# A change to a kernel

A Trainium2 kernel in Tile. Each change is traced through the code before it is run; then its result is given, and at the end why.

## The inputs

From the reference program:

~~~python
D_MODEL = 1024
BATCH = 1
SEQ = 1024
DEPTH = 1
DEC_BATCH = 8
DEC_SEQ = 8
PAST_LEN = 4096
PAGE_SIZE = 128
LRU_WIDTH = D_MODEL
LRU_BLOCKS = 16
LRU_BLOCK = LRU_WIDTH // LRU_BLOCKS
CONV_WIDTH = 4
LRU_C = 8.0
N_HEADS = 16
N_KV_HEADS = 4
HEAD_DIM = 64
GROUP = N_HEADS // N_KV_HEADS
Q_WIDTH = N_HEADS * HEAD_DIM
KV_WIDTH = N_KV_HEADS * HEAD_DIM
WINDOW = 128
ATTN_BLOCK = 128
PEER_HEADS = 8
N_KEYS = 128
N_EXPERTS = N_KEYS * N_KEYS
KEY_DIM = 128
PEER_TOPK = 16
N_ACTIVE = PEER_HEADS * PEER_TOPK
PEER_CHUNK = 128
IN_SPLITS = (LRU_WIDTH, LRU_WIDTH, Q_WIDTH, KV_WIDTH, KV_WIDTH, D_MODEL, D_MODEL)
IN_COLS = LRU_WIDTH * 2 + Q_WIDTH + KV_WIDTH * 2 + D_MODEL * 2
EPS = 1e-6
NEG_INF = -1e30
kernel_name = 'griffin_swa_sink_peer_hybrid_step'
~~~

The reference program's inputs, by name, type and shape:

~~~text
x_prompt: float32 [1, 1024, 1024]
x_sample: float32 [8, 8, 1024]
cache_conv: float32 [1, 8, 3, 1024]
state_lru: float32 [1, 8, 1024]
cache_k: float32 [1, 8, 128, 4, 64]
cache_v: float32 [1, 8, 128, 4, 64]
norm1_g: float32 [1, 1024]
w_in: float32 [1, 1024, 5632]
conv_w: float32 [1, 4, 1024]
conv_b: float32 [1, 1024]
rg_w_a: float32 [1, 16, 64, 64]
rg_b_a: float32 [1, 1024]
rg_w_x: float32 [1, 16, 64, 64]
rg_b_x: float32 [1, 1024]
rg_lambda: float32 [1, 1024]
q_norm_g: float32 [1, 64]
k_norm_g: float32 [1, 64]
attn_sinks: float32 [1, 16]
w_branch_lru: float32 [1, 1024, 1024]
w_branch_attn: float32 [1, 1024, 1024]
w_out: float32 [1, 1024, 1024]
norm2_g: float32 [1, 1024]
peer_w_query: float32 [1, 1024, 2048]
peer_sub_keys: float32 [1, 8, 2, 128, 128]
expert_u: float32 [1, 16384, 1024]
expert_v: float32 [1, 16384, 1024]
~~~

## The kernel

This version passes the check below. Parts that the changes do not touch are left out, as marked.

~~~python
import itertools
import numpy as np
from contextlib import ExitStack, nullcontext
import concourse.bass as bass
import concourse.tile as tile
from concourse import mybir
F32 = mybir.dt.float32
F32R = mybir.dt.float32r
BF16 = mybir.dt.bfloat16
I32 = mybir.dt.int32
U32 = mybir.dt.uint32
AF = mybir.ActivationFunctionType
ALU = mybir.AluOpType
AX = mybir.AxisListType
PSUM = bass.MemoryType.PSUM
DRAM = bass.MemoryType.DRAM
P = 128
D = 1024
KD = D // P
SEQ = 1024
NB_S = 8
T_S = 8
NS = NB_S * T_S
NH = 16
NKV = 4
HD = 64
WIN = 128
PH = 8
TOPK = 16
NSLOT = PH * TOPK
EPS = 1e-6
NEG = -1e30
FMIN = -3.4e38
PAIRS = [(a, b) for a in range(16) for b in range(16) if (a + 1) * (b + 1) <= 16]
NCAND = len(PAIRS)
SLOPES = [float(np.float32(2.0) ** np.float32(-8.0 * (h + 1) / NH)) for h in range(NH)]
BLOCKS = [(0, 256, True), (256, 640, False), (640, 1024, False)]
NTOT = SEQ + NS
NA = 384
ND = NTOT - NA
ROW0 = [sum(b - a + (NS if s else 0) for a, b, s in BLOCKS[:n]) for n in range(len(BLOCKS))]
GRP = 3
PACE = 120
N4 = 4
N1 = 11
NW = 3
NR = 3
GBL = 1
PAUSE = 17
PG1 = (5, 5, 4, 5, 2, 2, 0, 0)
PG2 = (6, 6, 5, 1, 2, 4, 2, 2)
LATE = 3
VJ = 1
EARLY = (4, 0)
ORDER = (4, 0, 1, 2, 3)
AT = 2304 + NKV * 512
CH = 32
def f32(ap):
    return ap.bitcast(F32)
class Kern:
    def __init__(self, ctx, tc, i, o):
        self.ctx, self.tc, self.nc, self.i, self.o = ctx, tc, tc.nc, i, o
        nc = self.nc
        cst = ctx.enter_context(tc.tile_pool(name="cst", bufs=1))
        self.dr = ctx.enter_context(tc.tile_pool(name="dr", bufs=1, space=DRAM))
        self.ident = cst.tile([P, P], F32, name="ident")
        nc.sync.dma_start(self.ident, i["c_ident"])
        self.iota = cst.tile([P, NCAND], F32, name="iota")
        self.hres_d = self.dr.tile([NTOT, D], F32, name="hres_d")
        self.g_d = self.dr.tile([ND // CH, P, P, CH], F32, name="g_d")
        self.kcar_d = self.dr.tile([P, NKV, P], F32, name="kcar_d")
        self.sT_d = self.dr.tile([P, 3, ND], F32, name="sT_d")
        self.xn2h_d = self.dr.tile([P, KD, ND], F32, name="xn2h_d")
        self.xn2l_d = self.dr.tile([P, KD, ND], F32, name="xn2l_d")
        self.xn2n_d = self.dr.tile([NA, D], F32, name="xn2n_d")
    def setup(self, c):
        tc, nc, i = self.tc, self.nc, self.i
        iota = self.s1([P, P], "iota")
        nc.sync.dma_start(iota, i["c_iota"])
        nc.vector.tensor_copy(self.iota, iota[:, 0:NCAND])
        self.iota4 = c.tile([P, P, 4], BF16, name="iota4")
        nc.vector.tensor_copy(self.iota4, iota.unsqueeze(2).to_broadcast([P, P, 4]))
        self.distP = c.tile([P, 2 * P], F32, name="distP")
        nc.sync.dma_start(self.distP, i["c_dist"])
        self.vt = c.tile([P, KD, 8], F32, name="vt")
        nc.sync.dma_start(self.vt, i["vecs"])
        self.sp2 = c.tile([P, KD], F32, name="sp2")
        lam = self.vt[:, :, 7]
        e = c.tile([P, KD], F32, name="e")
        w = c.tile([P, KD], F32, name="w")
        w2 = c.tile([P, KD], F32, name="w2")
        acc = c.tile([P, KD], F32, name="acc")
        nc.vector.tensor_scalar(e, lam, -1.0, None, op0=ALU.mult)
        nc.vector.tensor_tensor(e, e, lam, op=ALU.min)
        nc.scalar.activation(e, e, AF.Exp)
        nc.vector.tensor_scalar(w, e, 2.0, None, op0=ALU.add)
        nc.vector.reciprocal(w, w)
        nc.vector.tensor_tensor(w, w, e, op=ALU.mult)
        nc.vector.tensor_tensor(w2, w, w, op=ALU.mult)
        nc.vector.memset(acc, 1.0 / 17.0)
        for d in range(15, 0, -2):
            nc.vector.tensor_tensor(acc, acc, w2, op=ALU.mult)
            nc.vector.tensor_scalar(acc, acc, 1.0 / d, None, op0=ALU.add)
        nc.vector.tensor_tensor(acc, acc, w, op=ALU.mult)
        nc.vector.tensor_scalar(e, lam, -1.0, 0.0, op0=ALU.mult, op1=ALU.max)
        nc.vector.scalar_tensor_tensor(acc, acc, 2.0, e, op0=ALU.mult, op1=ALU.add)
        nc.vector.tensor_scalar(self.sp2, acc, 2.0, None, op0=ALU.mult)
        self.sm4 = c.tile([P, KD], F32, name="sm4")
        nc.vector.tensor_scalar(self.sm4, acc, -4.0, None, op0=ALU.mult)
        self.hb = c.tile([P, KD, 2], F32, name="hb")
        nc.vector.tensor_scalar(self.hb, self.vt[:, :, 5:7], 0.5, None, op0=ALU.mult)
        self.qg = c.tile([P, 1], F32, name="qg")
# ... lines 113 to 115 left out
        self.kg = c.tile([P, HD], F32, name="kg")
        nc.sync.dma_start(self.kg, i["k_norm_g"].partition_broadcast(P))
        self.snk = c.tile([P, NH], F32, name="snk")
        nc.sync.dma_start(self.snk, i["attn_sinks"].partition_broadcast(P))
        self.vcar = c.tile([P, NKV, P], F32, name="vcar")
        self.ccar = c.tile([P, KD, 3], F32, name="ccar")
        self.hcar = c.tile([P, KD], F32, name="hcar")
        nc.vector.memset(self.ccar, 0.0)
        nc.vector.memset(self.hcar, 0.0)
    def split(self, hi, lo, src, lo_eng=None):
        nc = self.nc
        nc.scalar.copy(hi, src)
        return (lo_eng or nc.vector).tensor_tensor(lo, src, f32(hi), op=ALU.subtract)
    def s4(self, shape, nm):
        return self.sp.tile(shape, F32, tag="s4", name=nm, bufs=N4)
    def s1(self, shape, nm):
        return self.sp.tile(shape, F32, tag="s1", name=nm, bufs=N1)
    def mm(self):
        return self.pp.tile([P, 512], F32, tag="mm", name="mm", bufs=3)
    def tr(self, shape=(P, 4, P)):
        return self.pp.tile(list(shape), F32, tag="tr", name="tr", bufs=3)
    def mm3(self, ps, terms, first=True, last=True):
        nc = self.nc
        n = len(terms)
        for j, (lh, ll, rh, rl) in enumerate(terms):
            nc.tensor.matmul(ps, lh, rh, start=first and j == 0, stop=False)
            nc.tensor.matmul(ps, lh, rl, start=False, stop=False)
            nc.tensor.matmul(ps, ll, rh, start=False, stop=last and j == n - 1)
    def rsqrt(self, y, v, nm):
        nc = self.nc
        shp = list(v.shape)
        t = self.sp.tile(shp, F32, tag="rs_t" + nm, name="rs_t" + nm, bufs=2)
        vh = self.sp.tile(shp, F32, tag="rs_v" + nm, name="rs_v" + nm, bufs=2)
        nc.vector.tensor_scalar(t.bitcast(I32), v.bitcast(I32), 1, None, op0=ALU.arith_shift_right)
        nc.vector.tensor_scalar(y.bitcast(I32), t.bitcast(I32), -1.0, float(0x5F3759DF), op0=ALU.mult, op1=ALU.add)
        nc.vector.tensor_scalar(vh, v, -0.5, None, op0=ALU.mult)
        for _ in range(3):
            nc.vector.tensor_tensor(t, y, y, op=ALU.mult)
            nc.vector.tensor_tensor(t, t, vh, op=ALU.mult)
            nc.vector.scalar_tensor_tensor(y, t, 1.5, y, op0=ALU.add, op1=ALU.mult)
    def load_c(self, src, c0):
        nc, sp = self.nc, self.sp
        hi = sp.tile([P, KD, P], F32R, tag="whi", name="whi", bufs=NW)
        lo = sp.tile([P, KD, P], F32R, tag="wlo", name="wlo", bufs=NW)
        raw = sp.tile([P, KD, P], F32, tag="wraw", name="wraw", bufs=NR)
        nc.sync.dma_start(raw, src.rearrange("(k p) c -> p k c", p=P)[:, :, c0:c0 + P])
        self.split(hi, lo, raw, nc.gpsimd)
        return hi, lo
    def load_n(self, src, c0):
        nc, sp = self.nc, self.sp
        out = []
        for h in range(2):
            hi = sp.tile([P, 4, 256], F32R, tag="whi", name="whi", bufs=NW)
            lo = sp.tile([P, 4, 256], F32R, tag="wlo", name="wlo", bufs=NW)
            raw = sp.tile([P, 4, 256], F32, tag="wraw", name="wraw", bufs=NR)
            self.wdma = nc.sync.dma_start(raw, src.rearrange("(k p) c -> p k c", p=P)[:, 4 * h:4 * h + 4, c0:c0 + 256])
            self.split(hi, lo, raw, nc.gpsimd)
            out.append((hi, lo))
        return out
    def proj_c(self, src, c0, xh, xl, n):
        wh, wl = self.load_c(src, c0)
        ps = self.mm()
        self.mm3(ps[:, 0:n], [(wh[:, k], wl[:, k], xh[:, k, 0:n], xl[:, k, 0:n]) for k in range(KD)])
        return ps[:, 0:n]
    def proj_n(self, w, xh, xl, c0, r):
        ps = self.mm()
        c = slice(c0, c0 + r)
        self.mm3(ps[0:r, 0:256], [(xh[:, k, c], xl[:, k, c], w[k // 4][0][:, k % 4, :], w[k // 4][1][:, k % 4, :]) for k in range(KD)])
        return ps[0:r, 0:256]
    def norm_T(self, src, r, gb, xh, xl, c0, keep=None):
        nc = self.nc
        ss = self.sp.tile([P, 1], F32, tag="nss", name="nss", bufs=2)
        y = self.sp.tile([P, 1], F32, tag="nsy", name="nsy", bufs=2)
# ... lines 189 to 201 left out
    def geom(self, bi):
        p0, p1, smp = BLOCKS[bi]
        nP = p1 - p0
        tiles = [(t * P, P) for t in range(nP // P)] + ([(nP, NS)] if smp else [])
        return p0, p1, smp, nP, nP + (NS if smp else 0), tiles
    def src_rows(self, bi, t):
        p0, p1, smp, nP, n, tiles = self.geom(bi)
        c0, r = tiles[t]
        return self.i["x_sample"] if c0 == nP else self.i["x_prompt"][p0 + c0:p0 + c0 + r, :]
    def norm1(self, bi):
        nc, i = self.nc, self.i
        p0, p1, smp, nP, n, tiles = self.geom(bi)
        xh = self.bp.tile([P, KD, n], F32R, tag="xh", name="xh")
        xl = self.bp.tile([P, KD, n], F32R, tag="xl", name="xl")
        gb = self.s4([P, D], "gb")
        nc.sync.dma_start(gb, i["norm1_g"].partition_broadcast(P))
        for t, (c0, r) in enumerate(tiles):
            xt = self.sp.tile([P, D], F32, tag="sb", name="xt", bufs=6) if bi == 0 else self.s4([P, D], "xt")
            nc.sync.dma_start(xt[0:r], self.src_rows(bi, t))
            self.norm_T(xt[0:r], r, gb, xh, xl, c0)
        return xh, xl
    def trunk(self, bi, x, raw, bg):
        tc, nc, i, o, bp = self.tc, self.nc, self.i, self.o, self.bp
        p0, p1, smp, nP, n, tiles = self.geom(bi)
        TT = len(tiles)
        r0 = ROW0[bi]
        xh, xl = x
        self.pg = PG2 if bi == len(BLOCKS) - 1 else PG1
        ah = bp.tile([P, KD, n], F32R, tag="bh", name="ah")
        al = bp.tile([P, KD, n], F32R, tag="bl", name="al")
        self.attention(bi, xh, xl, ah, al, raw, bg)
        mg = bp.tile([P, KD, n], F32, tag="big", name="mg")
# ... lines 234 to 244 left out
        lh = bp.tile([P, KD, n], F32R, tag="bh", name="lh")
        ll = bp.tile([P, KD, n], F32R, tag="bl", name="ll")
        self.otag = "s4"
        self.lru(bi, n, nP, xh, xl, lh, ll, bg)
        self.otag = "sb"
# ... lines 250 to 257 left out
        gh = bp.tile([P, KD, n], F32R, tag="bh", name="gh")
        gl = bp.tile([P, KD, n], F32R, tag="bl", name="gl")
# ... lines 260 to 263 left out
        hr = bp.tile([P, TT, D], F32, tag="big", name="hr")
        for t, (c0, r) in enumerate(tiles):
# ... lines 266 to 273 left out
        for t, (c0, r) in enumerate(tiles):
            nc.sync.dma_start(self.hres_d[r0 + c0:r0 + c0 + r, :], hr[0:r, t, :])
        yh = bp.tile([P, KD, n], F32R, tag="bh", name="yh")
        yl = bp.tile([P, KD, n], F32R, tag="bl", name="yl")
        gb = self.s4([P, D], "gb")
        nc.sync.dma_start(gb, i["norm2_g"].partition_broadcast(P))
        for t, (c0, r) in enumerate(tiles):
# ... lines 281 to 293 left out
    def qkv(self, bi, c, xh, xl, put=None):
        w = self.load_n(self.i["w_in"], 2048 + c * 256)
        out = []
        for t, (c0, r) in enumerate(self.geom(bi)[5]):
            ps = self.proj_n(w, xh, xl, c0, r)
            out.append(put(t, r) if put else self.s1([P, 256], "raw"))
            if c < 5:
                self.nc.scalar.copy(out[t][0:r], ps)
            else:
                self.nc.scalar.copy(out[t], ps.rearrange("p (k d) -> p k d", d=HD).unsqueeze(2).to_broadcast([r, NKV, 2, HD]))
        return out
    def attention(self, bi, xh, xl, ah, al, raw, bg):
        tc, nc, i, o, sp = self.tc, self.nc, self.i, self.o, self.sp
        p0, p1, smp, nP, n, tiles = self.geom(bi)
        NT = nP // P
        TT = len(tiles)
        last = p1 == SEQ
        KC = P + n
        at = sp.tile([P, AT], F32, tag="at", name="at", bufs=1)
# ... lines 313 to 315 left out
        qn = self.bp.tile([P, TT, D], F32, tag="big", name="qn")
        if bi > 0:
            nc.sync.dma_start(kT[:, :, 0:P], self.kcar_d)
        for c in ORDER:
            dst = [qn[:, t, c * 256:(c + 1) * 256] if c < 4 else kn[:, t, :] for t in range(TT)]
            src = raw.get(c) or self.qkv(bi, c, xh, xl, lambda t, r: dst[t])
            ss = sp.tile([P, TT, 4], F32, tag="ss", name="ss", bufs=2)
            rs = sp.tile([P, TT, 4], F32, tag="rs", name="rs", bufs=2)
            if smp:
                nc.vector.memset(ss, 1.0)
            for t, (c0, r) in enumerate(tiles):
                sq = self.s4([P, 256], "sq")
                nc.scalar.activation(sq[0:r], src[t][0:r], AF.Square)
                nc.vector.tensor_reduce(ss[0:r, t], sq[0:r].rearrange("p (h d) -> p h d", d=HD), axis=AX.X, op=ALU.add)
            nc.vector.tensor_scalar(ss, ss, 1.0 / HD, EPS, op0=ALU.mult, op1=ALU.add)
            self.rsqrt(rs, ss, "k")
            for t, (c0, r) in enumerate(tiles):
                h3 = lambda x: x[0:r].rearrange("p (h d) -> p h d", d=HD)
                s3 = h3(dst[t])
                nc.vector.tensor_tensor(s3, h3(src[t]), rs[0:r, t].unsqueeze(2).to_broadcast([r, 4, HD]), op=ALU.mult)
                if c < 4:
                    continue
                nc.vector.tensor_tensor(s3, s3, self.kg[0:r].unsqueeze(1).to_broadcast([r, NKV, HD]), op=ALU.mult)
                kd = self.s4([P, NKV, 2, HD], "kd")
                nc.scalar.copy(kd[0:r], s3.unsqueeze(2).to_broadcast([r, NKV, 2, HD]))
                pt = self.tr()
                for j in range(NKV):
                    nc.tensor.transpose(pt[:, j, 0:r], kd[0:r, j].rearrange("p a d -> p (a d)"), self.ident[0:r, 0:r])
                nc.scalar.copy(kT[:, :, P + c0:P + c0 + r], pt[:, :, 0:r])
            bg(self.pg[6])
        if last:
            nc.sync.dma_start(o["k_prompt"], kn[:, NT - 1, :])
        def scores(t, j, qT):
            c0 = t * P
            first = bi == 0 and t == 0
            b0 = P if first else 0
            S = 2 * P - b0
            sb = sp.tile([P, 4, 256], F32, tag="sb", name="sb", bufs=6)
            for par in range(2):
                pss = self.mm().rearrange("p (g s) -> p g s", s=256)
                pr = slice(par * HD, par * HD + HD)
                for g2 in range(2):
                    nc.tensor.matmul(pss[:, g2, 0:S], qT[pr, 2 * j + g2, :], kT[pr, j, c0 + b0:c0 + 2 * P], start=True, stop=True)
                for g2 in range(2):
                    g = 2 * g2 + par
                    nc.vector.scalar_tensor_tensor(sb[:, g, 0:S], self.distP[:, b0:], -SLOPES[4 * j + g],
                                                   pss[:, g2, 0:S], op0=ALU.mult, op1=ALU.add)
            sm = sp.tile([P, 4, 4], F32, tag="sm", name="sm", bufs=3)
            m4, z4, e4, nm = (sm[:, x, :] for x in range(4))
            sk = self.snk[:, 4 * j:4 * j + 4]
            nc.vector.tensor_reduce(m4, sb[:, :, 0:S], axis=AX.X, op=ALU.max)
            nc.vector.tensor_tensor(m4, m4, sk, op=ALU.max)
            nc.vector.tensor_scalar(nm, m4, -1.0, None, op0=ALU.mult)
            nc.vector.tensor_tensor(e4, sk, m4, op=ALU.subtract)
            for g in range(4):
                nc.scalar.activation(sb[:, g, 0:S], sb[:, g, 0:S], AF.Exp, bias=nm[:, g:g + 1], accum_out=z4[:, g:g + 1])
            nc.scalar.activation(e4, e4, AF.Exp)
            nc.vector.tensor_tensor(z4, z4, e4, op=ALU.add)
            nc.vector.reciprocal(z4, z4)
            nc.gpsimd.tensor_tensor(sb[:, :, 0:S], sb[:, :, 0:S], z4.unsqueeze(2).to_broadcast([P, 4, S]), op=ALU.mult)
            return sb
        def weigh(t, j, sb):
            c0 = t * P
            first = bi == 0 and t == 0
            ks = [1] if first else [0, 1]
            pT = self.s4([P, 2, 4, P], "pT")
            for u in ks:
                pt = self.tr()
                off = 0 if first else u * P
                for g in range(4):
                    nc.tensor.transpose(pt[:, g, :], sb[:, g, off:off + P], self.ident)
                nc.scalar.copy(pT[:, u], pt)
            pso = self.pp.tile([P, 512], F32, tag="po", name="pso", bufs=2)
            for u in ks:
                if u == 1:
                    v = vd[:, t, j]
                else:
                    v = vd[:, t - 1, j] if t > 0 else self.vcar[:, j, :].rearrange("p (a d) -> p a d", a=2)
                nc.tensor.matmul(pso, v.rearrange("p a d -> p (a d)"),
                                 pT[:, u].rearrange("p g q -> p (g q)"), start=(u == ks[0]), stop=(u == 1))
            po = pso.rearrange("p (g q) -> p g q", q=P)
            for par in range(2):
                pp = slice(par * HD, (par + 1) * HD)
                self.split(ah[pp, 2 * j:2 * j + 2, c0:c0 + P], al[pp, 2 * j:2 * j + 2, c0:c0 + P], po[pp, par::2, :])
        sbt = self.smp_scores(nP, NT, qn, kn, vd, kT) if smp else None
        late = []
        for t in range(NT):
            qT = sp.tile([P, KD, P], F32, tag="sb", name="qT", bufs=6)
            for h in range(2):
                pt = self.tr()
                for k in range(4):
                    c = (h * 4 + k) * P
                    nc.tensor.transpose(pt[:, k, :], qn[:, t, c:c + P], self.ident)
                nc.scalar.activation(qT[:, 4 * h:4 * h + 4, :], pt, AF.Copy, scale=self.qg[:, 0:1])
            for j in range(NKV):
                late.append((t, j, scores(t, j, qT)))
                bg(self.pg[7])
                if t == 0 and j == (1 if smp else VJ):
                    self.qkv(bi, 5, xh, xl, lambda t, r: vd[0:r, t])
                if len(late) > (1 if smp else LATE) and (t or j >= VJ):
                    weigh(*late.pop(0))
        for u in late:
            weigh(*u)
        if last:
            nc.sync.dma_start(o["v_prompt"].rearrange("s (k d) -> s k d", d=HD), vd[:, NT - 1, :, 0, :])
        else:
            nc.sync.dma_start(self.kcar_d, kT[:, :, nP:P + nP])
            nc.scalar.copy(self.vcar, vd[:, NT - 1].rearrange("p k a d -> p k (a d)"))
        if smp:
            with tc.issue_after(self.wdma.ins):
                self.smp_caches(NT, kn, vd)
            self.smp_weigh(nP, NT, vd, sbt, ah, al)
    def smp_scores(self, nP, t, qn, kn, vd, kT):
        nc, i, o, sp = self.nc, self.i, self.o, self.sp
        NSK = WIN + NS
        snk = sp.tile([P, 1], F32, tag="snks", name="snks", bufs=1)
# ... lines 432 to 440 left out
        sbt = [sp.tile([P, 4, NSK], F32, tag="sb", name="sbs", bufs=6) for _ in range(2)]
# ... lines 442 to 456 left out
        sm = sp.tile([P, 4, NB_S], F32, tag="sms", name="sms", bufs=1)
# ... lines 458 to 465 left out
        nc.scalar.activation(e8, nm8, AF.Exp, bias=snk[:, 0:1])
# ... lines 467 to 471 left out
    def smp_caches(self, t, kn, vd):
        nc, i, o = self.nc, self.i, self.o
        for nm, src in (("k", kn[0:NS, t, :]), ("v", None)):
            dst = o[nm + "_sample"]
            nc.sync.dma_start(dst[:, 0:WIN - T_S, :], i["cache_" + nm][:, T_S:, :])
            if nm == "k":
                nc.sync.dma_start(dst[:, WIN - T_S:, :], src)
            else:
                nc.sync.dma_start(dst[:, WIN - T_S:, :].rearrange("b t (k d) -> b t k d", d=HD), vd[0:NS, t, :, 0, :])
    def smp_weigh(self, nP, t, vd, sbt, ah, al):
        nc, i, sp = self.nc, self.i, self.sp
# ... lines 483 to 489 left out
        for b in range(NB_S):
# ... lines 491 to 493 left out
            if b % 2 == 0:
                cvs.append(sp.tile([P, 2, NKV, 2, HD], F32, tag="sb", name="cv", bufs=6))
                nc.sync.dma_start(cvs[-1], i["cache_vv"][b:b + 2].rearrange("b s k a d -> s b k a d"))
        for j in range(NKV):
            pso = self.pp.tile([P, 512], F32, tag="po", name="pso", bufs=2)[:, 0:NB_S * 4 * T_S]
# ... lines 499 to 510 left out
    def lru(self, bi, n, nP, xh, xl, lh, ll, bg):
        nc, i, o = self.nc, self.i, self.o
        smp = n > nP
        sp = self.sp
# ... lines 515 to 517 left out
        if smp:
# ... lines 519 to 521 left out
            ccT = sp.tile([P, KD, 32], F32, tag="ccT", name="ccT", bufs=1)
# ... lines 523 to 527 left out
        st = sp.tile([P, KD, 36], F32, tag="st", name="st", bufs=1) if smp or last else None
        vt = self.vt
        def front(k):
# ... lines 531 to 540 left out
            if smp:
                xs = sp.tile([P, NB_S, 3 + T_S], F32, tag="xs", name="xs", bufs=2)
# ... lines 543 to 551 left out
        def gelu(k):
            ps = self.proj_c(i["w_in"], 1024 + k * P, xh, xl, n)
            ge = self.s1([P, n], "ge")
            nc.scalar.activation(ge, ps, AF.Gelu_apprx_tanh)
            return ge
        def gates(k, xc, A, U, Y):
# ... lines 558 to 562 left out
            T = self.s1([P, n], "T")
# ... lines 564 to 573 left out
        def scan(c, A, U, Y, ges):
            nc.scalar.activation(Y, Y, AF.Sqrt, scale=0.25)
            nc.vector.tensor_tensor(U, U, Y, op=ALU.mult)
            for m in range(2):
                k = 2 * c + m
                if smp:
                    av = A[:, m, nP:n].rearrange("p (b t) -> p b t", t=T_S)[:, :, 0]
                    uv = U[:, m, nP:n].rearrange("p (b t) -> p b t", t=T_S)[:, :, 0]
                    hv = sp.tile([P, NB_S], F32, tag="hvs", name="hvs", bufs=2)
# ... lines 583 to 597 left out
        for c in range(6):
# ... lines 599 to 602 left out
            if 1 <= c <= 4:
                ge[c - 1] = [gelu(2 * (c - 1) + m) for m in range(2)]
                au[c - 1] = [sp.tile([P, 2, n], F32, tag="sb", name=x, bufs=6) for x in "AUY"]
# ... lines 606 to 623 left out
    def subkeys(self):
        nc, i = self.nc, self.i
        self.skT = [self.sp.tile([P, 8, P], F32, tag="sb", name="skT", bufs=6) for _ in range(2)]
        for h in range(2):
            nc.sync.dma_start(self.skT[h], i["keysT"][:, 8 * h:8 * h + 8])
    def retrieve(self, bi, tiles, n, yh, yl, bg):
        nc, i, xp = self.nc, self.i, self.xp
        TT = len(tiles)
        self.subkeys()
        v16 = self.bp.tile([P, TT, 16, TOPK], F32, tag="v16", name="v16")
        i16 = self.bp.tile([P, TT, 16, TOPK], U32, tag="i16", name="i16")
        if True:
            for g in range(16):
# ... lines 637 to 639 left out
                for t, (c0, r) in enumerate(tiles):
                    s = self.tr((P, P))
                    nc.tensor.matmul(s[0:r], qr[:, c0:c0 + r], self.skT[g // 8][:, g % 8, :], start=True, stop=True)
                    va, vb = v16[0:r, t, g, 0:8], v16[0:r, t, g, 8:16]
                    nc.vector.max(va, s[0:r])
                    nc.vector.max_index(i16[0:r, t, g, 0:8], va, s[0:r])
                    s2 = self.sp.tile([P, P], F32, tag="s2", name="s2", bufs=1)
# ... lines 647 to 651 left out
    def choose(self, bi):
        nc, xp = self.nc, self.xp
        p0, p1, smp, nP, n, tiles = self.geom(bi)
        v16, i16 = self.top
        r0 = ROW0[bi]
        late = []
        for t, (c0, r) in enumerate(tiles):
            fi = xp.tile([P, 16, TOPK], F32, tag="fi", name="fi", bufs=1)
# ... lines 660 to 663 left out
            cd = xp.tile([P, PH, NCAND], F32, tag="cd", name="cd", bufs=1)
            ce = xp.tile([P, PH, NCAND], F32, tag="ce", name="ce", bufs=1)
            a = 0
            pos = 0
            while a < 16:
                nb = 16 // (a + 1)
                na = len([x for x in range(16) if 16 // (x + 1) == nb])
                for dst, s in ((cd, vv), (ce, fv)):
                    nc.vector.tensor_tensor(
                        dst[0:r, :, pos:pos + na * nb].rearrange("p h (x y) -> p h x y", y=nb),
                        s[:, :, 0, a:a + na].unsqueeze(3).to_broadcast([r, PH, na, nb]),
                        s[:, :, 1, 0:nb].unsqueeze(2).to_broadcast([r, PH, na, nb]), op=ALU.add)
                a += na
                pos += na * nb
            bv = xp.tile([P, PH, TOPK], F32, tag="bv", name="bv", bufs=1)
            bi_ = xp.tile([P, PH, TOPK], U32, tag="bi", name="bi", bufs=1)
            for h in range(PH):
                ba, bb = bv[0:r, h, 0:8], bv[0:r, h, 8:16]
                nc.vector.max(ba, cd[0:r, h])
                nc.vector.max_index(bi_[0:r, h, 0:8], ba, cd[0:r, h])
                c2 = xp.tile([P, NCAND], F32, tag="c2", name="c2", bufs=1)
                nc.vector.match_replace(c2[0:r], ba, cd[0:r, h], FMIN)
                nc.vector.max(bb, c2[0:r])
                nc.vector.max_index(bi_[0:r, h, 8:16], bb, c2[0:r])
                yield
            bf = xp.tile([P, PH, TOPK], F32, tag="bf", name="bf", bufs=1)
            nc.vector.tensor_copy(bf[0:r], bi_[0:r])
            ev = xp.tile([P, PH, TOPK], F32, tag="ev", name="ev", bufs=1)
            for h in range(PH):
                eq = xp.tile([P, TOPK, NCAND], F32, tag="eq", name="eq", bufs=2)
                nc.vector.tensor_tensor(eq[0:r], self.iota[0:r].unsqueeze(1).to_broadcast([r, TOPK, NCAND]),
                                        bf[0:r, h].unsqueeze(2).to_broadcast([r, TOPK, NCAND]), op=ALU.is_equal)
                nc.gpsimd.tensor_tensor(eq[0:r], eq[0:r], ce[0:r, h].unsqueeze(1).to_broadcast([r, TOPK, NCAND]), op=ALU.mult)
                nc.vector.tensor_reduce(ev[0:r, h], eq[0:r], axis=AX.X, op=ALU.add)
                yield
            if r0 >= ND:
                gv = self.gA[:, t]
            else:
                ft = xp.tile([P, 3, NSLOT], F32, tag="ft", name="ft", bufs=2)
                gv = ft[:, 2].rearrange("p (h s) -> p h s", h=PH)
            sz = xp.tile([P, PH], F32, tag="sz", name="sz", bufs=1)
            nc.vector.tensor_copy(sz[0:r], bv[0:r, :, 0])
            nc.vector.tensor_tensor(bv[0:r], bv[0:r], sz[0:r].unsqueeze(2).to_broadcast([r, PH, TOPK]), op=ALU.subtract)
            nc.scalar.activation(bv[0:r], bv[0:r], AF.Exp)
            nc.vector.tensor_reduce(sz[0:r], bv[0:r], axis=AX.X, op=ALU.add)
            nc.vector.reciprocal(sz[0:r], sz[0:r])
            nc.vector.tensor_tensor(gv[0:r], bv[0:r], sz[0:r].unsqueeze(2).to_broadcast([r, PH, TOPK]), op=ALU.mult)
            if r0 >= ND:
                nc.vector.tensor_copy(self.iA[:, t], ev)
            else:
                e32 = xp.tile([P, NSLOT], I32, tag="bi", name="e32", bufs=1)
                i12 = xp.tile([P, 2, NSLOT], I32, tag="cd", name="i12", bufs=1)
                nc.vector.tensor_copy(e32[0:r], ev[0:r].rearrange("p h s -> p (h s)"))
                nc.vector.tensor_scalar(i12[0:r, 0], e32[0:r], 7, None, op0=ALU.arith_shift_right)
                nc.vector.tensor_scalar(i12[0:r, 1], e32[0:r], 127, None, op0=ALU.bitwise_and)
                nc.vector.tensor_copy(ft[0:r, 0:2], i12[0:r])
                late.append((ft, r, r0 + c0))
                if len(late) > 1:
                    self.slots_T(*late.pop(0))
                yield
        for u in late:
            for _ in range(PAUSE):
                yield
            self.slots_T(*u)
    def slots_T(self, ft, r, n0):
        nc = self.nc
        pt = self.tr((P, 3, P))
        for x in range(3):
            nc.tensor.transpose(pt[:, x, 0:r], ft[0:r, x], self.ident[0:r, 0:r])
        sl = self.xp.tile([P, 3, P], F32, tag="sl", name="sl", bufs=1)
        nc.scalar.copy(sl[:, :, 0:r], pt[:, :, 0:r])
        nc.sync.dma_start(self.sT_d[:, :, n0:n0 + r], sl[:, :, 0:r])
    def gather_steps(self, gp, gps):
        nc, i, o = self.nc, self.i, self.o
        for t in range(NA // P):
            st = gp.tile([P, D], F32, tag="st", name="st", bufs=2)
            nc.sync.dma_start(st, self.xn2n_d[t * P:(t + 1) * P, :])
            xt = gps.tile([P, D], F32, tag="gx", name="xt", bufs=1)
            nc.scalar.copy(xt, st)
            hv = gp.tile([P, NSLOT], F32, tag="hv", name="hv", bufs=2)
            ia = self.iA[:, t].rearrange("p h s -> p (h s)")
            for s in range(NSLOT):
                row = gp.tile([P, D], F32, tag="row", name="row", bufs=4)
                nc.gpsimd.indirect_dma_start(out=row, out_offset=None, in_=i["expert_u"],
                                             in_offset=bass.IndirectOffsetOnAxis(ap=ia[:, s:s + 1], axis=0))
                nc.vector.scalar_tensor_tensor(row, row, 1.0, xt, op0=ALU.mult, op1=ALU.mult, accum_out=hv[:, s:s + 1])
                yield
            nc.scalar.activation(hv, hv, AF.Gelu_apprx_tanh)
            nc.vector.tensor_tensor(hv, hv, self.gA[:, t].rearrange("p h s -> p (h s)"), op=ALU.mult)
            st = gp.tile([P, D], F32, tag="st", name="st", bufs=2)
            nc.sync.dma_start(st, self.hres_d[ND + t * P:ND + (t + 1) * P, :])
            acc = gps.tile([P, D], F32, tag="gx", name="acc", bufs=1)
            nc.scalar.copy(acc, st)
            for s in range(NSLOT):
                row = gp.tile([P, D], F32, tag="row", name="row", bufs=4)
                nc.gpsimd.indirect_dma_start(out=row, out_offset=None, in_=i["expert_v"],
                                             in_offset=bass.IndirectOffsetOnAxis(ap=ia[:, s:s + 1], axis=0))
                nc.vector.scalar_tensor_tensor(acc, row, hv[:, s:s + 1], acc, op0=ALU.mult, op1=ALU.add)
                yield
            st = gp.tile([P, D], F32, tag="st", name="st", bufs=2)
            nc.scalar.copy(st, acc)
            nc.sync.dma_start(o["y"][ND + t * P:ND + (t + 1) * P, :], st)
    def pump(self, k):
        for _ in range(k):
            next(self.steps, None)
    def build_g(self, bi):
        nc, sp = self.nc, self.sp
        p0, p1, smp, nP, n, tiles = self.geom(bi)
        for ch in range(ROW0[bi] // CH, (ROW0[bi] + n) // CH):
            sg = sp.tile([P, AT], F32, tag="at", name="sg", bufs=1)[:, 0:P * CH].rearrange("p (i n) -> p i n", i=P)
            sT = sp.tile([P, 3, CH], F32, tag="sT", name="sT", bufs=1)
            nc.sync.dma_start(sT, self.sT_d[:, :, ch * CH:(ch + 1) * CH])
            s16 = sp.tile([P, 5, CH], BF16, tag="s16", name="s16", bufs=1)
            nc.scalar.copy(s16[:, 0:3], sT)
            for x in (2, 3):
                nc.vector.tensor_tensor(sT[:, 2], sT[:, 2], s16[:, x], op=ALU.subtract)
                nc.vector.tensor_copy(s16[:, x + 1], sT[:, 2])
            for t4 in range(CH // 4):
                n0 = t4 * 4
                col = lambda x: s16[:, x, n0:n0 + 4].unsqueeze(1).to_broadcast([P, P, 4])
                oij = self.sp.tile([P, 4, P, 4], BF16, tag=self.otag, name="oij", bufs=N4 if self.otag == "s4" else 6)
                oj, wh, wm, wl = (oij[:, x] for x in range(4))
                nc.vector.tensor_tensor(oj, self.iota4, col(1), op=ALU.is_equal)
                nc.vector.tensor_tensor(wh, self.iota4, col(0), op=ALU.is_equal)
                nc.gpsimd.tensor_tensor(wl, wh, col(4), op=ALU.mult)
                nc.vector.tensor_tensor(wm, wh, col(3), op=ALU.mult)
                nc.vector.tensor_tensor(wh, wh, col(2), op=ALU.mult)
                pt = self.tr()
                for x in range(4):
                    nc.tensor.matmul(pt[:, x, :], oj[:, :, x], wh[:, :, x], start=True, stop=False)
                    nc.tensor.matmul(pt[:, x, :], oj[:, :, x], wm[:, :, x], start=False, stop=False)
                    nc.tensor.matmul(pt[:, x, :], oj[:, :, x], wl[:, :, x], start=False, stop=True)
                nc.scalar.copy(sg[:, :, t4 * 4:t4 * 4 + 4], pt.rearrange("p x i -> p i x"))
                if t4 == CH // 4 - 1:
                    nc.sync.dma_start(self.g_d[ch], sg)
                yield
    def dense_x(self):
        self.dx = [self.bp.tile([P, 4, ND], F32R, tag=t, name="dx") for t in ("xh", "xl", "big", "bh")]
        for n, t in enumerate(self.dx):
            h = 4 * (n % 2)
            self.nc.sync.dma_start(f32(t), (self.xn2h_d, self.xn2l_d)[n // 2][:, h:h + 4, :])
    def dense(self):
        tc, nc, i, o = self.tc, self.nc, self.i, self.o
        H = ND // 2
        halves = [(0, H), (H, ND)]
        with ExitStack() as cx:
            up = cx.enter_context(tc.tile_pool(name="up", bufs=2))
            vp = cx.enter_context(tc.tile_pool(name="vp", bufs=GRP + 1))
            with tc.tile_pool(name="xp2", bufs=1) as self.xp:
                for _ in self.choose(len(BLOCKS) - 1):
                    pass
            gps = cx.enter_context(tc.tile_pool(name="gps", bufs=1, space=PSUM))
            self.steps = self.gather_steps(cx.enter_context(tc.tile_pool(name="gp", bufs=1)), gps)
            ngat = 2 * NSLOT * (NA // P)
            done = 0
            psc = cx.enter_context(tc.tile_pool(name="dpsc", bufs=3, space=PSUM))
            pou = cx.enter_context(tc.tile_pool(name="dpou", bufs=3, space=PSUM))
            ac = [self.bp.tile([P, 4, ND], F32, tag="bl", name="dac0"), up.tile([P, 4, ND], F32, tag="dac", name="dac1", bufs=1)]
            groups = [list(range(s, min(s + GRP, P))) for s in range(0, P, GRP)]
            for gi, grp in enumerate(groups):
                acts = []
                for e in grp:
                    uh = up.tile([P, KD, P], F32R, tag="uh", name="uh")
                    ul = up.tile([P, KD, P], F32R, tag="ul", name="ul")
                    un = up.tile([P, KD, P], F32, tag="raw", name="un", bufs=3)
                    nc.sync.dma_start(un, i["expert_uT"][e])
                    self.split(uh, ul, un, nc.gpsimd)
                    if e % 4 == 0:
                        gts = []
                        for a, b in halves:
                            gts.append(up.tile([P, H // CH, 4, CH], F32, tag="gt", name="gt", bufs=3))
                            nc.sync.dma_start(gts[-1], self.g_d[a // CH:b // CH, :, e:e + 4, :].rearrange("c j e n -> j c e n"))
                    ah = vp.tile([P, ND], F32R, tag="ah", name="ah")
                    al = vp.tile([P, ND], F32R, tag="al", name="al")
                    for (a, b), gt in zip(halves, gts):
                        ps = psc.tile([P, 512], F32, tag="sc", name="sc")
                        self.mm3(ps[:, 0:b - a], [(uh[:, k, :], ul[:, k, :], self.dx[k // 4][:, k % 4, a:b], self.dx[2 + k // 4][:, k % 4, a:b]) for k in range(KD)])
                        ge = ps[:, 0:b - a]
                        nc.scalar.activation(ge, ge, AF.Gelu_apprx_tanh)
                        gv = ge.rearrange("j (c n) -> j c n", n=CH)
                        nc.vector.tensor_tensor(gv, gv, gt[:, :, e % 4, :], op=ALU.mult)
                        self.split(ah[:, a:b], al[:, a:b], ge)
                    vh = vp.tile([P, D], F32R, tag="vh", name="vh")
                    vl = vp.tile([P, D], F32R, tag="vl", name="vl")
                    vn = up.tile([P, D], F32, tag="raw", name="vn", bufs=3)
# ... lines 849 to 855 left out
                for k in range(KD):
                    c = slice(k * P, (k + 1) * P)
                    for a, b in halves:
                        ps = pou.tile([P, 512], F32, tag="ou", name="ou")
# ... lines 860 to 866 left out
            for t0 in range(0, ND, P):
                r = min(P, ND - t0)
                yt = up.tile([P, D], F32, tag="raw", name="yt", bufs=3)
                nc.sync.dma_start(yt[0:r], self.hres_d[t0:t0 + r, :])
                for h in range(2):
                    pt = psc.tile([P, 4, P], F32, tag="sc", name="tr")
# ... lines 873 to 877 left out
    def run(self):
        tc, ctx = self.tc, self.ctx
        gp = ctx.enter_context(tc.tile_pool(name="ga", bufs=1))
        self.gA = gp.tile([P, NA // P, PH, TOPK], F32, name="gA")
        self.iA = gp.tile([P, NA // P, PH, TOPK], I32, name="iA")
        NBK = len(BLOCKS)
        self.bp = ctx.enter_context(tc.tile_pool(name="bp", bufs=1))
        with ExitStack() as cy:
            tcst = cy.enter_context(tc.tile_pool(name="tcst", bufs=1))
            self.xp = cy.enter_context(tc.tile_pool(name="xp", bufs=1))
            self.sp = cy.enter_context(tc.tile_pool(name="sp", bufs=1))
            self.pp = cy.enter_context(tc.tile_pool(name="pp", bufs=1, space=PSUM))
# ... lines 890 to 892 left out
            def bg(k, ins=None):
                with tc.issue_after(ins.ins) if ins else nullcontext():
                    for _ in range(k):
                        next(steps, None)
# ... lines 897 to 901 left out
_FLAT = {
# ... lines 903 to 909 left out
_OUT = {
# ... lines 911 to 921 left out
    sb = np.full((P, NB_S, WIN + NS), NEG, np.float32)
# ... lines 923 to 934 left out
def _program():
    import concourse.bacc as _bacc
    nc = _bacc.Bacc("TRN2", target_bir_lowering=False, num_devices=1)
    shapes = dict(_FLAT)
    shapes.update({k: v.shape for k, v in _constants().items()})
    shapes["c_sink"] = (P, 1)
    shapes["expert_uT"] = (P, P, KD, P)
    shapes["gate_a"] = shapes["gate_x"] = (P, KD, P)
    shapes["cache_vv"] = (NB_S, WIN, NKV, 2, HD)
    shapes["vecs"] = (P, KD, 8)
    shapes["keysT"] = (P, 16, P)
    shapes["cache_kT"] = (NB_S, HD, NKV, WIN)
    i = {k: nc.dram_tensor("in_" + k, v, F32, kind="ExternalInput").ap() for k, v in shapes.items()}
    o = {k: nc.dram_tensor("out_" + k, v, F32, kind="ExternalOutput").ap() for k, v in _OUT.items()}
    with tile.TileContext(nc, schedule_with_timeline_sim=True) as tc:
        with ExitStack() as ctx:
            Kern(ctx, tc, i, o).run()
    return nc
# ... lines 953 to 980 left out
~~~

## The check

Each version is built for the chip and then run in the instruction-level simulator with its race detector on. The run must end, and the outputs must be finite and agree with the reference within bounds. A version can fail by a data race, a semaphore race, a deadlock, NaN or inf, wrong values, a read of memory that it has not written, or a refusal by the build. The simulator fills memory that was never written with NaN and refuses most reads of bytes that still belong to an earlier tile. Tile gives a tile its slot at its first write; tiles of one tag take their slots in the order in which the code first writes them, while other ready work may be reordered; a deadlock over slots is found when the kernel is built. The race detector takes semaphore waits and drains, with what follows from them, as order. Queue order serves between TensorE's matmuls and transposes, except in the row-tile case below; on another engine it does not order a compute instruction's write after an earlier compute instruction's read, whatever the distance. It also counts as data races, when nothing orders them, two engines on one PSUM bank and 32-partition quadrant, reads included; two matmuls from different row tiles of one tiling mode into one bank and quadrant; and two Pool instructions in which different Q7 cores both read or both write the same 16 partitions, the cores being counted from each operand's start partition. A wait on an engine's compute instruction covers its earlier compute instructions. Most reads of SBUF or PSUM bytes last written under another tensor's name are refused, padding included.

## Change 1, to the kernel above

~~~diff
--- before.py
+++ after.py
@@ -33,6 +33,7 @@
 FMIN = -3.4e38
 PAIRS = [(a, b) for a in range(16) for b in range(16) if (a + 1) * (b + 1) <= 16]
 NCAND = len(PAIRS)
+STEP = 32768
 SLOPES = [float(np.float32(2.0) ** np.float32(-8.0 * (h + 1) / NH)) for h in range(NH)]
 BLOCKS = [(0, 256, True), (256, 640, False), (640, 1024, False)]
 NTOT = SEQ + NS
@@ -55,6 +56,8 @@
 ORDER = (4, 0, 1, 2, 3)
 AT = 2304 + NKV * 512
 CH = 32
+NF = 8
+CF = 16
 def f32(ap):
     return ap.bitcast(F32)
 class Kern:
@@ -69,7 +72,9 @@
         self.hres_d = self.dr.tile([NTOT, D], F32, name="hres_d")
         self.g_d = self.dr.tile([ND // CH, P, P, CH], F32, name="g_d")
         self.kcar_d = self.dr.tile([P, NKV, P], F32, name="kcar_d")
-        self.sT_d = self.dr.tile([P, 3, ND], F32, name="sT_d")
+        self.sT_d = self.dr.tile([P, ND], F32, name="sT_d")
+        self.ft_d = self.dr.tile([NF, ND, NSLOT], BF16, name="ft_d")
+        self.fc_d = self.dr.tile([NF, 2, P], BF16, name="fc_d")
         self.xn2h_d = self.dr.tile([P, KD, ND], F32, name="xn2h_d")
         self.xn2l_d = self.dr.tile([P, KD, ND], F32, name="xn2l_d")
         self.xn2n_d = self.dr.tile([NA, D], F32, name="xn2n_d")
@@ -77,9 +82,27 @@
         tc, nc, i = self.tc, self.nc, self.i
         iota = self.s1([P, P], "iota")
         nc.sync.dma_start(iota, i["c_iota"])
-        nc.vector.tensor_copy(self.iota, iota[:, 0:NCAND])
-        self.iota4 = c.tile([P, P, 4], BF16, name="iota4")
-        nc.vector.tensor_copy(self.iota4, iota.unsqueeze(2).to_broadcast([P, P, 4]))
+        nc.vector.tensor_scalar(self.iota, iota[:, 0:NCAND], float(STEP), None, op0=ALU.mult)
+        row = self.s4([1, NF, 2, P], "row")
+        sq = self.s1([1, 2, P], "sq")
+        si = self.s1([1, 2, P], "si").bitcast(I32)
+        io = iota[0:1, :]
+        nc.vector.memset(row, 0.0)
+        nc.vector.tensor_tensor(si[:, 0], io, io, op=ALU.mult)
+        nc.vector.tensor_scalar(si[:, 1], si[:, 0], 127, None, op0=ALU.bitwise_and)
+        nc.vector.tensor_scalar(si[:, 0], si[:, 0], 7, None, op0=ALU.arith_shift_right)
+        nc.vector.tensor_copy(sq, si)
+        for x in range(2):
+            nc.vector.memset(row[:, 3 * x, x], 128.0)
+            nc.vector.memset(row[:, 3 * x + 1, x], 1.0)
+            nc.vector.tensor_scalar(row[:, 3 * x + 2, x], io, -2.0, None, op0=ALU.mult)
+            nc.vector.tensor_scalar(row[:, 6, x], sq[:, 0], 128.0, None, op0=ALU.mult)
+            nc.vector.tensor_copy(row[:, 7, x], sq[:, 1])
+        rb = self.s1([1, NF, 2, P], "rb", BF16)
+        nc.vector.tensor_copy(rb, row)
+        nc.sync.dma_start(self.fc_d, rb[0])
+        self.fcmp = c.tile([NF, 2 * P], BF16, name="fcmp")
+        nc.sync.dma_start(self.fcmp, self.fc_d.rearrange("f x c -> f (x c)"))
         self.distP = c.tile([P, 2 * P], F32, name="distP")
         nc.sync.dma_start(self.distP, i["c_dist"])
         self.vt = c.tile([P, KD, 8], F32, name="vt")
@@ -128,8 +151,8 @@
         return (lo_eng or nc.vector).tensor_tensor(lo, src, f32(hi), op=ALU.subtract)
     def s4(self, shape, nm):
         return self.sp.tile(shape, F32, tag="s4", name=nm, bufs=N4)
-    def s1(self, shape, nm):
-        return self.sp.tile(shape, F32, tag="s1", name=nm, bufs=N1)
+    def s1(self, shape, nm, dt=F32):
+        return self.sp.tile(shape, dt, tag="s1", name=nm, bufs=N1)
     def mm(self):
         return self.pp.tile([P, 512], F32, tag="mm", name="mm", bufs=3)
     def tr(self, shape=(P, 4, P)):
@@ -372,7 +395,8 @@
             nc.scalar.activation(e4, e4, AF.Exp)
             nc.vector.tensor_tensor(z4, z4, e4, op=ALU.add)
             nc.vector.reciprocal(z4, z4)
-            nc.gpsimd.tensor_tensor(sb[:, :, 0:S], sb[:, :, 0:S], z4.unsqueeze(2).to_broadcast([P, 4, S]), op=ALU.mult)
+            for g in range(4):
+                nc.scalar.activation(sb[:, g, 0:S], sb[:, g, 0:S], AF.Copy, scale=z4[:, g:g + 1])
             return sb
         def weigh(t, j, sb):
             c0 = t * P
@@ -687,20 +711,20 @@
                 nc.vector.max_index(bi_[0:r, h, 8:16], bb, c2[0:r])
                 yield
             bf = xp.tile([P, PH, TOPK], F32, tag="bf", name="bf", bufs=1)
-            nc.vector.tensor_copy(bf[0:r], bi_[0:r])
+            nc.vector.tensor_scalar(bf[0:r], bi_[0:r], float(STEP), None, op0=ALU.mult)
+            nc.vector.tensor_tensor(ce[0:r], ce[0:r], self.iota[0:r].unsqueeze(1).to_broadcast([r, PH, NCAND]), op=ALU.add)
             ev = xp.tile([P, PH, TOPK], F32, tag="ev", name="ev", bufs=1)
             for h in range(PH):
                 eq = xp.tile([P, TOPK, NCAND], F32, tag="eq", name="eq", bufs=2)
-                nc.vector.tensor_tensor(eq[0:r], self.iota[0:r].unsqueeze(1).to_broadcast([r, TOPK, NCAND]),
-                                        bf[0:r, h].unsqueeze(2).to_broadcast([r, TOPK, NCAND]), op=ALU.is_equal)
-                nc.gpsimd.tensor_tensor(eq[0:r], eq[0:r], ce[0:r, h].unsqueeze(1).to_broadcast([r, TOPK, NCAND]), op=ALU.mult)
-                nc.vector.tensor_reduce(ev[0:r, h], eq[0:r], axis=AX.X, op=ALU.add)
+                nc.vector.tensor_tensor(eq[0:r], ce[0:r, h].unsqueeze(1).to_broadcast([r, TOPK, NCAND]),
+                                        bf[0:r, h].unsqueeze(2).to_broadcast([r, TOPK, NCAND]), op=ALU.subtract)
+                nc.vector.tensor_reduce(ev[0:r, h], eq[0:r], axis=AX.X, op=ALU.min, apply_absolute_value=True)
                 yield
             if r0 >= ND:
                 gv = self.gA[:, t]
             else:
-                ft = xp.tile([P, 3, NSLOT], F32, tag="ft", name="ft", bufs=2)
-                gv = ft[:, 2].rearrange("p (h s) -> p h s", h=PH)
+                ft = xp.tile([P, NSLOT], F32, tag="ft", name="ft", bufs=2)
+                gv = ft.rearrange("p (h s) -> p h s", h=PH)
             sz = xp.tile([P, PH], F32, tag="sz", name="sz", bufs=1)
             nc.vector.tensor_copy(sz[0:r], bv[0:r, :, 0])
             nc.vector.tensor_tensor(bv[0:r], bv[0:r], sz[0:r].unsqueeze(2).to_broadcast([r, PH, TOPK]), op=ALU.subtract)
@@ -712,12 +736,19 @@
                 nc.vector.tensor_copy(self.iA[:, t], ev)
             else:
                 e32 = xp.tile([P, NSLOT], I32, tag="bi", name="e32", bufs=1)
-                i12 = xp.tile([P, 2, NSLOT], I32, tag="cd", name="i12", bufs=1)
+                x12 = xp.tile([P, 2, 3, NSLOT], I32, tag="cd", name="x12", bufs=1)
+                fb = xp.tile([P, NF, NSLOT], BF16, tag="fb", name="fb", bufs=1)
                 nc.vector.tensor_copy(e32[0:r], ev[0:r].rearrange("p h s -> p (h s)"))
-                nc.vector.tensor_scalar(i12[0:r, 0], e32[0:r], 7, None, op0=ALU.arith_shift_right)
-                nc.vector.tensor_scalar(i12[0:r, 1], e32[0:r], 127, None, op0=ALU.bitwise_and)
-                nc.vector.tensor_copy(ft[0:r, 0:2], i12[0:r])
-                late.append((ft, r, r0 + c0))
+                nc.vector.tensor_scalar(x12[0:r, 0, 2], e32[0:r], 7, None, op0=ALU.arith_shift_right)
+                nc.vector.tensor_scalar(x12[0:r, 1, 2], e32[0:r], 127, None, op0=ALU.bitwise_and)
+                nc.vector.tensor_tensor(x12[0:r, :, 0], x12[0:r, :, 2], x12[0:r, :, 2], op=ALU.mult)
+                nc.vector.tensor_scalar(x12[0:r, :, 1], x12[0:r, :, 0], 127, None, op0=ALU.bitwise_and)
+                nc.vector.tensor_scalar(x12[0:r, :, 0], x12[0:r, :, 0], 7, None, op0=ALU.arith_shift_right)
+                nc.scalar.copy(fb[0:r, 0:6], x12[0:r].rearrange("p x f s -> p (x f) s"))
+                nc.vector.memset(fb[0:r, 6:8], 1.0)
+                n0 = r0 + c0
+                nc.sync.dma_start(self.ft_d[:, n0:n0 + r, :].rearrange("f n s -> n f s"), fb[0:r])
+                late.append((ft, r, n0))
                 if len(late) > 1:
                     self.slots_T(*late.pop(0))
                 yield
@@ -727,12 +758,11 @@
             self.slots_T(*u)
     def slots_T(self, ft, r, n0):
         nc = self.nc
-        pt = self.tr((P, 3, P))
-        for x in range(3):
-            nc.tensor.transpose(pt[:, x, 0:r], ft[0:r, x], self.ident[0:r, 0:r])
-        sl = self.xp.tile([P, 3, P], F32, tag="sl", name="sl", bufs=1)
-        nc.scalar.copy(sl[:, :, 0:r], pt[:, :, 0:r])
-        nc.sync.dma_start(self.sT_d[:, :, n0:n0 + r], sl[:, :, 0:r])
+        pt = self.tr((P, P))
+        nc.tensor.transpose(pt[:, 0:r], ft[0:r], self.ident[0:r, 0:r])
+        sl = self.xp.tile([P, P], F32, tag="sl", name="sl", bufs=1)
+        nc.scalar.copy(sl[:, 0:r], pt[:, 0:r])
+        nc.sync.dma_start(self.sT_d[:, n0:n0 + r], sl[:, 0:r])
     def gather_steps(self, gp, gps):
         nc, i, o = self.nc, self.i, self.o
         for t in range(NA // P):
@@ -769,34 +799,43 @@
     def build_g(self, bi):
         nc, sp = self.nc, self.sp
         p0, p1, smp, nP, n, tiles = self.geom(bi)
+        late = []
+        def product(ch, t4, sg, oij):
+            pt = self.tr()
+            for x in range(4):
+                nc.tensor.matmul(pt[:, x, :], oij[:, x, 1], oij[:, x, 0], start=True, stop=True)
+            nc.scalar.copy(sg[:, :, t4 * 4:t4 * 4 + 4], pt.rearrange("p x i -> p i x"))
+            if t4 == CH // 4 - 1:
+                nc.sync.dma_start(self.g_d[ch], sg)
         for ch in range(ROW0[bi] // CH, (ROW0[bi] + n) // CH):
-            sg = sp.tile([P, AT], F32, tag="at", name="sg", bufs=1)[:, 0:P * CH].rearrange("p (i n) -> p i n", i=P)
-            sT = sp.tile([P, 3, CH], F32, tag="sT", name="sT", bufs=1)
-            nc.sync.dma_start(sT, self.sT_d[:, :, ch * CH:(ch + 1) * CH])
-            s16 = sp.tile([P, 5, CH], BF16, tag="s16", name="s16", bufs=1)
-            nc.scalar.copy(s16[:, 0:3], sT)
-            for x in (2, 3):
-                nc.vector.tensor_tensor(sT[:, 2], sT[:, 2], s16[:, x], op=ALU.subtract)
-                nc.vector.tensor_copy(s16[:, x + 1], sT[:, 2])
+            sw = sp.tile([P, 2, CH], F32, tag="sw", name="sw", bufs=2)
+            nc.sync.dma_start(sw[:, 0], self.sT_d[:, ch * CH:(ch + 1) * CH])
+            nc.scalar.activation(sw[:, 1], sw[:, 0], AF.Copy, scale=-1.0)
             for t4 in range(CH // 4):
-                n0 = t4 * 4
-                col = lambda x: s16[:, x, n0:n0 + 4].unsqueeze(1).to_broadcast([P, P, 4])
-                oij = self.sp.tile([P, 4, P, 4], BF16, tag=self.otag, name="oij", bufs=N4 if self.otag == "s4" else 6)
-                oj, wh, wm, wl = (oij[:, x] for x in range(4))
-                nc.vector.tensor_tensor(oj, self.iota4, col(1), op=ALU.is_equal)
-                nc.vector.tensor_tensor(wh, self.iota4, col(0), op=ALU.is_equal)
-                nc.gpsimd.tensor_tensor(wl, wh, col(4), op=ALU.mult)
-                nc.vector.tensor_tensor(wm, wh, col(3), op=ALU.mult)
-                nc.vector.tensor_tensor(wh, wh, col(2), op=ALU.mult)
-                pt = self.tr()
-                for x in range(4):
-                    nc.tensor.matmul(pt[:, x, :], oj[:, :, x], wh[:, :, x], start=True, stop=False)
-                    nc.tensor.matmul(pt[:, x, :], oj[:, :, x], wm[:, :, x], start=False, stop=False)
-                    nc.tensor.matmul(pt[:, x, :], oj[:, :, x], wl[:, :, x], start=False, stop=True)
-                nc.scalar.copy(sg[:, :, t4 * 4:t4 * 4 + 4], pt.rearrange("p x i -> p i x"))
-                if t4 == CH // 4 - 1:
-                    nc.sync.dma_start(self.g_d[ch], sg)
+                if t4 % (CF // 4) == 0:
+                    n0 = ch * CH + t4 * 4
+                    fq = sp.tile([NF, CF, NSLOT], BF16, tag="fq", name="fq", bufs=2)
+                    nc.sync.dma_start(fq, self.ft_d[:, n0:n0 + CF, :])
+                if t4 == 0 and late:
+                    product(*late.pop(0))
+                if t4 == 0:
+                    sg = sp.tile([P, AT], F32, tag="at", name="sg", bufs=1)[:, 0:P * CH].rearrange("p (i n) -> p i n", i=P)
+                oij = self.sp.tile([P, 4, 2, P], F32, tag=self.otag, name="oij", bufs=N4 if self.otag == "s4" else 6)
+                for x2 in range(2):
+                    ps = self.tr((P, 2, 2, P))
+                    for x in range(2):
+                        m = (t4 * 4) % CF + 2 * x2 + x
+                        nc.tensor.matmul(ps[:, x].rearrange("p a c -> p (a c)"), fq[:, m, :], self.fcmp, start=True, stop=True)
+                    nc.scalar.activation(oij[:, 2 * x2:2 * x2 + 2, 1, :], ps[:, :, 1, :], AF.Relu, scale=-1.0, bias=1.0)
+                    for x in range(2):
+                        m = t4 * 4 + 2 * x2 + x
+                        nc.scalar.activation(oij[:, 2 * x2 + x, 0, :], ps[:, x, 0, :], AF.Relu, scale=sw[:, 1, m:m + 1], bias=sw[:, 0, m:m + 1])
+                if late:
+                    product(*late.pop(0))
+                late.append((ch, t4, sg, oij))
                 yield
+        for u in late:
+            product(*u)
     def dense_x(self):
         self.dx = [self.bp.tile([P, 4, ND], F32R, tag=t, name="dx") for t in ("xh", "xl", "big", "bh")]
         for n, t in enumerate(self.dx):
~~~

### Trace

1. Hunks in the diff's order.
 - Constants `STEP`, `NF = 8`, `CF = 16`.
 - DRAM: `sT_d` shrinks to [P, ND]; `ft_d` [8, 704, 128] BF16 and `fc_d` [8, 2, 128] BF16 are new.
 - `setup`: `iota` is scaled by 32768 and `iota4` goes. New are `row` (tag s4), `sq`, `si`, `rb` (tag s1) and `fcmp` in pool `c`.
 - `s1` gains a dtype.
 - `scores`: one Pool multiply becomes four ScalarE copies.
 - `choose`: the index lookup becomes subtract and absolute min; `x12` takes tag cd, `fb` is new, `ft` shrinks.
 - `slots_T`: one transpose instead of three.
 - `build_g`: `sw` and `fq` are new, `oij` becomes F32 [P, 4, 2, P], and the products run one step late.

2. Numbers of the lookup. `ce` becomes expert + 32768·pos, with pos up to 49 because NCAND = 16+8+5+4+3+2+2+2+8 = 50. The largest value is 1605632 + 16383, below 2^24, so fp32 holds it. Subtracting `bf` = 32768·index leaves the expert id at the match. Elsewhere the absolute value is at least 32768 − 16383 = 16385, above any id, so the min picks the match. `self.iota` has no other printed reader. This closes.

3. Numbers of the features. `x12[x]` holds v²>>7, v²&127 and v. Against rows 128, 1, −2c, 128·(c²>>7) and c²&127, the matmul gives (v−c)². Each factor has at most 8 significant bits (254; 126·128), so BF16 is exact. Relu(1 − d) is 1 at a match and 0 otherwise; Relu(w − w·d) is w at a match and 0 elsewhere, w being a softmax weight. The result in `pt` is oj.T @ w, as before. Values close.

4. Writers before readers. `row` is zeroed by `nc.vector.memset(row, 0.0)` before the partial writes. `fb[0:r]` is fully written: 0:6 by the copy, 6:8 by the memset. `fcmp` is written by a DMA from `fc_d`, itself written from `rb`. `sw[:, 1]` is made from `sw[:, 0]`. In `build_g`, trip ch = 0, t4 = 0 loads `fq` for 16 columns, t4 = 4 loads the next 16, and m runs 0 to 15 within each. No unwritten read shows.

5. `sg` ordering: "at" has one slot. At t4 = 0 of a later chunk, `if t4 == 0 and late: product(*late.pop(0))` finishes the previous chunk and issues its `g_d` store before the new `sg` is first written by a later `product`. At the last trip, `for u in late` drains the remaining product. No circle of slots is visible here.

6. Engine legality. The new matmuls take 8 partitions from partition 0 on both sides, BF16, and write 256 columns of fp32 in a tr slot, [2, 2, 128]·4 = 2048 bytes, one bank. ScalarE reads PSUM and writes SBUF, with [P, 1] pointers for scale and bias. The F32 product takes operands with unit column step. No fault here. `rb[0]` drops the partition axis in a DMA source; what the builder makes of that is not printed, so nothing rests on it.

7. Space. Does `row`, one partition only, cost space? Shape [1, 8, 2, 128] F32 is 8·2·128·4 = 8192 bytes in the free dimension. The Trainium skill's SBUF page gives about 208 KiB usable per partition, 212992 bytes, and bytes are spent per partition whatever the row count. A tag's slots take the size of its largest tile. Other printed s4 tiles are at most 4096 bytes (`gb` [P, D], `pT`, old `oij`), so the four s4 slots go from 16384 to 32768 bytes.
 `rb` is 8·2·128·2 = 4096 bytes in tag s1, whose largest printed tile before was `ge`/`T` [P, 384] F32 = 1536. By the printed tiles, eleven slots go from 16896 to 45056 bytes.

8. The total before, from printed tiles, as a check on the count.
 - cst: 512 + 200 = 712. ga: 1536 + 1536 = 3072.
 - bp: xh, xl, big, bh, bl at 8·384·4 = 12288 each, 61440; v16 and i16 3072 each; 67584.
 - tcst: 4036 plus `iota4` 1024 = 5060.
 - xp: 1024 + 1600 + 1600 + 512 + 512 + 200 + 512 + 512 + 6400 + 3072 + 32 + 1536 = 17512.
 - sp: s4 16384, s1 16896, whi/wlo/wraw 36864, at 4352·4 = 17408, sb 6·4096 = 24576, together 112128; small tags (s2 512, st 1152, ccT 1024, xs 704, sT 384, s16 320, others about 788) 4884; 117012.
 
 Sum: 210952, leaving about 2040 bytes. This agrees with a passing build that is nearly full.

9. The total after. tcst: 4036 + `fcmp` 512 = 4548. xp: cd grows to 2·3·128·4 = 3072, `fb` adds 2048, `ft` falls to 1024 and `sl` to 512, giving 17960. sp: 112128 + 16384 + 28160 = 156672; small tags 4884 − 704 + `sw` 512 + `fq` 2·16·128·2 = 8192, giving 12884; 169556. Sum: 712 + 3072 + 67584 + 4548 + 17960 + 169556 = 263432 bytes. That is 50440 over 212992, and over the full 224 KiB (229376) as well.

10. Could these pools not be open together? `run` enters `bp`, then `tcst`, `xp`, `sp` on one ExitStack `cy`, so all coexist. Could a left-out line already hold an s4 or s1 tile as large? Then the earlier version would itself have needed at least 16 KiB or 28 KiB more than the 210952 counted, and it builds. Could the one-time tiles be returned after setup? They are slots of tags, sized for the whole life of the pool. The suspicion stands.

11. Remaining places, briefly. The `scores` change keeps each normalisation behind `reciprocal(z4)` by a tracked dependency. The removed Pool instructions take no manual wait with them, since Tile derives them all.

12. Weighing. Arithmetic, initialisation and slot order close on the printed lines. The space does not: `row` in s4 and `rb` in s1 multiply one-partition constants by 4 and 11 slots, in an SBUF with about 2 KiB spare. This is met at allocation, on every schedule, before anything runs. The forecast is a build refusal for lack of SBUF space.

Verdict before the run: the build refuses it (chance of passing: 5 in 100).

### Result

The version was refused by the build.

~~~text
ValueError: Not enough space for pool "sp" with 165.96875 kb per partition, max_allocated=0 in MemoryType.SB. There was 116.09375 kb per partition left
  Pool allocated at kernel.py:927
  line 1010, in kernel: r = _run(_program(), [arrays], core_ids=[0]).results[0]
  line 989, in _program: with ExitStack() as ctx:
~~~

## Trying a fix

Steps 7 to 9 found it: `row` and `rb` enlarge every s4 and s1 slot, and `fq` adds 8192 bytes, hence 165.96875 kb for "sp" against 116.09375 left. Moving only the constants saves about 43.2 kb, short of 49.875, so `fq` and `fb` must shrink or share too.

~~~diff
--- before.py
+++ after.py
@@ -58,5 +58,5 @@
 CH = 32
 NF = 8
-CF = 16
+CF = 4
 def f32(ap):
     return ap.bitcast(F32)
@@ -84,5 +84,5 @@
         nc.sync.dma_start(iota, i["c_iota"])
         nc.vector.tensor_scalar(self.iota, iota[:, 0:NCAND], float(STEP), None, op0=ALU.mult)
-        row = self.s4([1, NF, 2, P], "row")
+        row = self.sp.tile([1, NF, 2, P], F32, tag="at", name="row", bufs=1)
         sq = self.s1([1, 2, P], "sq")
         si = self.s1([1, 2, P], "si").bitcast(I32)
@@ -99,5 +99,5 @@
             nc.vector.tensor_scalar(row[:, 6, x], sq[:, 0], 128.0, None, op0=ALU.mult)
             nc.vector.tensor_copy(row[:, 7, x], sq[:, 1])
-        rb = self.s1([1, NF, 2, P], "rb", BF16)
+        rb = self.sp.tile([1, NF, 2, P], BF16, tag="s4", name="rb", bufs=N4)
         nc.vector.tensor_copy(rb, row)
         nc.sync.dma_start(self.fc_d, rb[0])
@@ -738,5 +738,5 @@
                 e32 = xp.tile([P, NSLOT], I32, tag="bi", name="e32", bufs=1)
                 x12 = xp.tile([P, 2, 3, NSLOT], I32, tag="cd", name="x12", bufs=1)
-                fb = xp.tile([P, NF, NSLOT], BF16, tag="fb", name="fb", bufs=1)
+                fb = xp.tile([P, NF, NSLOT], BF16, tag="eq", name="fb", bufs=2)
                 nc.vector.tensor_copy(e32[0:r], ev[0:r].rearrange("p h s -> p (h s)"))
                 nc.vector.tensor_scalar(x12[0:r, 0, 2], e32[0:r], 7, None, op0=ALU.arith_shift_right)
~~~

`row` fits the 17408-byte "at" slot, `rb` a 4096-byte s4 slot and `fb` a 3200-byte "eq" slot. With `fq` at 2048 bytes for both slots, the pools together take 256 bytes less than in the passing kernel, so space closes. `eq` is free when `fb` is written. The risks are a slot circle from `oij` living one step longer, and the source `rb[0]`, neither settled by the first run. Chance of passing: 66 in 100.

The patched version passed the check.

The pass confirms that the pools fit, and with them `rb[0]` and the late `oij` for the check; it was not run on a chip. It cures the fault, leaving 1312 bytes by count. "`fq` and `fb` must shrink or share too" is too strong: `CF = 4` with one `fq` slot saves 7168, above 6880. Given up: `fq` loads four times as often, `fb` shares `eq`, and the first `at` waits for `row`.

## Why change 1 failed

An SBUF pool reserves, for each tag, `bufs` slots of that tag's largest tile, and all SBUF pools open together share one budget. The slot rule is step 7's, borne out by the refusal. Before the change `row` and `rb` did not exist, and `i12` (1024 bytes) lay inside the 1600-byte `cd` slot. In the patch, dropping only the `fb` edit would overflow by 736 bytes, by count (not run).

On a chip. The build refuses this version, so no program exists and nothing reaches a chip.

The trace in hindsight. The forecast was right. Step 7 decided it, with the totals of steps 8 and 9.

Step 9: `sp` is "169556"; the message gives 169952. Of the 396 missing bytes, padding `sp`'s printed small tiles to 32 bytes gives 268; the other 128 must come from left-out lines. "50440 over 212992" is 51072 by the message, because the room was also counted 236 too large (119116 against 118880).

Step 10: "28 KiB more" should be 28160 bytes, 27.5 KiB. It also puts `bp` on `cy`; the code enters `bp` on `ctx`, before `cy` opens, so the pools still coexist.

Steps 8 and 9 count only printed tiles and so miss what the left-out lines hold. With the same 632 bytes (396 and 236) taken off, and 352 more because the left-out `xr` is the largest s1 tile (1568 bytes when padded, not 1536), step 8's spare of "about 2040 bytes" is 1056. Step 12 names only `row` and `rb`; without both, 6880 bytes would still be missing. Step 6's doubt about `rb[0]` was not settled by the refusal; the patched version keeps that line and passed, which settles it for the check.

To carry over. When a change puts a tile, even a one-partition constant, into a shared tag while SBUF is nearly full, take its free-dimension bytes, compare them with the tag's largest tile, and multiply the excess by the tag's `bufs`. Add the new and grown tags of every SBUF pool open at the same time, the same pool included, and subtract those that went or shrank.
